# A change to a kernel

A Trainium2 kernel in raw Bass. Each change is traced through the code before it is run; then its result is given, and at the end why.

## The inputs

From the reference program:

~~~python
D_MODEL = 1024
BATCH = 1
SEQ = 512
DEPTH = 1
DEC_BATCH = 8
DEC_SEQ = 1
PAST_LEN = 1024
PAGE_SIZE = 128
LRU_WIDTH = D_MODEL // 2
LRU_BLOCKS = 8
LRU_BLOCK = LRU_WIDTH // LRU_BLOCKS
CONV_WIDTH = 4
LRU_C = 8.0
N_HEADS = 8
N_KV_HEADS = 2
HEAD_DIM = 64
Q_PER_KV = N_HEADS // N_KV_HEADS
ATTN_WIDTH = N_HEADS * HEAD_DIM
KV_WIDTH = N_KV_HEADS * HEAD_DIM
WINDOW = 128
BLOCK = 128
MIX_WIDTH = LRU_WIDTH + ATTN_WIDTH
IN_WIDTH = 2 * LRU_WIDTH + ATTN_WIDTH + 2 * KV_WIDTH
SPLITS = (LRU_WIDTH, 2 * LRU_WIDTH, 2 * LRU_WIDTH + ATTN_WIDTH, 2 * LRU_WIDTH + ATTN_WIDTH + KV_WIDTH)
N_GROUPS = 4
EXPERTS_PER_GROUP = 8
N_EXPERTS = N_GROUPS * EXPERTS_PER_GROUP
TOP_K = 2
D_EXPERT = D_MODEL // 4
DEEPNORM_ALPHA = (2.0 * DEPTH) ** 0.25
DEEPNORM_BETA = (8.0 * DEPTH) ** -0.25
LN_EPS = 1e-5
RMS_EPS = 1e-6
kernel_name = 'hymba_rglru_swa_sink_hier_moe_deepnorm_step'
~~~

The reference program's inputs, by name, type and shape:

~~~text
x_prompt: float32 [1, 512, 1024]
x_sample: float32 [8, 1, 1024]
c_prompt: float32 [1, 1024]
c_sample: float32 [8, 1024]
state_conv: float32 [1, 8, 3, 512]
state_h: float32 [1, 8, 512]
cache_k: float32 [1, 8, 128, 2, 64]
cache_v: float32 [1, 8, 128, 2, 64]
w_ada: float32 [1, 1024, 6144]
b_ada: float32 [1, 6144]
w_in: float32 [1, 1024, 1792]
conv_w: float32 [1, 4, 512]
conv_b: float32 [1, 512]
w_rg_a: float32 [1, 8, 64, 64]
b_rg_a: float32 [1, 8, 64]
w_rg_x: float32 [1, 8, 64, 64]
b_rg_x: float32 [1, 8, 64]
lru_lambda: float32 [1, 512]
sinks: float32 [1, 8]
g_lru: float32 [1, 512]
g_attn: float32 [1, 512]
w_out: float32 [1, 1024, 1024]
ln1_g: float32 [1, 1024]
ln1_b: float32 [1, 1024]
w_group: float32 [1, 1024, 4]
b_group: float32 [1, 4]
w_router: float32 [1, 4, 1024, 8]
b_router: float32 [1, 4, 8]
w_gate: float32 [1, 32, 1024, 256]
w_up: float32 [1, 32, 1024, 256]
w_down: float32 [1, 32, 256, 1024]
ln2_g: float32 [1, 1024]
ln2_b: float32 [1, 1024]
~~~

## The kernel

This version passes the check below. Parts that the changes do not touch are left out, as marked.

~~~python
import concourse.bass as bass
from concourse import mybir
from contextlib import ExitStack
F32 = mybir.dt.float32
BF16 = mybir.dt.bfloat16
I32 = mybir.dt.int32
U32 = mybir.dt.uint32
ALU = mybir.AluOpType
ACT = mybir.ActivationFunctionType
AX = mybir.AxisListType
P = 128
D = 1024
KD = D // P
T = 512
NS = 8
NT = T + NS
TT = T // P
HALF = 256
NC = NS + 1
W = 512
FW = W // P
# ... lines 22 to 24 left out
NH, NKV, HD = 8, 2, 64
G = NH // NKV
WIN = 128
NG, EPG, NE = 4, 8, 32
DE = 256
NA, NB = EPG, (NE - EPG) // 2
# ... lines 31 to 41 stand in the diff
SCALE = HD ** -0.5
# ... lines 43 to 48 left out
def build(nc, A, O):
    ctx = ExitStack()
    with ctx:
        base = (nc.sbuf_base + 63) // 64 * 64
# ... lines 53 to 60 left out
        def row(name, shape, region, off, dt=F32):
            return place(name, shape, at[region] + off, dt)
        def small(name, shape, dt=F32):
            n = 1
            for s in shape[1:]:
                n *= s
            n *= 2 if dt == BF16 else 4
            t = place(name, shape, small_at[0], dt)
            small_at[0] += (n + 31) // 32 * 32
            assert small_at[0] <= nc.sbuf_usable_end, small_at
            return t
        late_at = [27648]
        def late(name, shape, dt=F32):
            n = 4
            for d in shape[1:]:
                n *= d
            t = row(name, shape, "w", late_at[0], dt)
            late_at[0] += (n + 31) // 32 * 32
            assert late_at[0] <= size["w"]
            return t
        x_tok = row("x_tok", [P, TT + 1, D], "x", 0)
        hT = row("hT", [P, KD, NT], "h", 0)
        yT = row("yT", [P, 2 * FW, NT], "y", 0)
# ... lines 84 to 90 left out
        wrg = row("wrg", [P, 2, FW, P], "w", 21792)
# ... lines 92 to 103 stand in the diff
        ps = row("ps", [P, 2, WIN + 1], "m", 12320)
# ... lines 105 to 108 left out
        knv = row("knv", [NS, 2, P], "m", 16512)
# ... lines 110 to 116 stand in the diff
            row(f"ada_m{j}", [P, 2048], "m", 8192 * j)[:, :] for j in range(2)]
# ... lines 118 to 128 left out
        qT = row("qT", [P, FW, NT], "r", 71744)
# ... lines 130 to 139 left out
        LGT = row("LGT", [NG + NE, NT], "r", 90112)
        rs = row("rs", [P, 264], "r", 96448)
# ... lines 142 to 148 stand in the diff
        yout = row("yout", [P, 2, D], "w", 0)
        ident = small("ident", [P, P])
# ... lines 151 to 153 left out
        ones = small("ones", [P, 32])
        iota_e = small("iota_e", [P, NE])
        iota_i = small("iota_i", [P, NE], I32)
# ... lines 157 to 162 stand in the diff
        tail_in = small("tail_in", [P, FW, 20])
        sinks8 = small("sinks8", [P, 2, NH])
# ... lines 165 to 171 left out
        rT = small("rT", [P, TT + 1, 2])
        brt = small("brt", [NG + NE, 1])
# ... lines 174 to 179 stand in the diff
        rank = small("rank", [P, TT + 1, 2])
        slot = small("slot", [P, TT + 1, 2], U32)
        umax = late("umax", [P, NU])
        unum_i = late("unum_i", [P, 2, NU], I32)
        unum = late("unum", [P, NU])
        uend = late("uend", [P, NU])
# ... lines 186 to 194 stand in the diff
        cand = row("cand", [P, TT + 1, NE], "y", 13152)
# ... lines 196 to 200 left out
        rank_i = late("rank_i", [P, 2, TT + 1, 2], I32)
        shift_i = late("shift_i", [P, TT + 1, 2], I32)
# ... lines 203 to 218 stand in the diff
        h_dram = nc.dram_tensor("h_dram", (NT, D), F32).ap()
        x1_dram = nc.dram_tensor("x1_dram", (NT, D), F32).ap()
        y_dram = nc.dram_tensor("y_dram", (2 * NT, D), F32).ap()
        table = nc.dram_tensor("table", (P * NSTEP, 2), I32).ap()
        def sem(name):
            return ctx.enter_context(nc.semaphore(name))
        c_in, x_in, small_in, kv_in, brow_in, wrg_in = (sem(n) for n in ("c_in", "x_in", "small_in", "kv_in", "brow_in", "wrg_in"))
        ada_in = [sem(f"ada_in{i}") for i in range(4)]
# ... lines 227 to 235 stand in the diff
        small_ps, small_ready = sem("small_ps"), sem("small_ready")
        ada_used, m_ready, m_stored = sem("ada_used"), sem("m_ready"), sem("m_stored")
        mT_ps, mT_ready = sem("mT_ps"), sem("mT_ready")
        h_v, h_a = sem("h_v"), sem("h_a")
        win_ps, zin_ready = sem("win_ps"), sem("zin_ready")
        xc_ready, gate_ps, gate_tanh, decay_ready = sem("xc_ready"), sem("gate_ps"), sem("gate_tanh"), sem("decay_ready")
        bnorm_ready, broot_ready, lru_done, gelu_ready = sem("bnorm_ready"), sem("broot_ready"), sem("lru_done"), sem("gelu_ready")
# ... lines 243 to 246 left out
        snb_ready, sexp_done, sP_ready, sPT_ps, sPT_ready, sO_ps, sO_stored = (sem(n) for n in (
# ... lines 248 to 250 left out
        PT_ps, PT_ready, O_ps, O_stored = (sem(n) for n in ("PT_ps", "PT_ready", "O_ps", "O_stored"))
        sq_ready, ss_sum_ps, ms_ready, rs_ready, rT_ready = (sem(n) for n in (
            "sq_ready", "ss_sum_ps", "ms_ready", "rs_ready", "rT_ready"))
        yg_ready, L_ps, A_ps, L_ready, A_used = (sem(n) for n in (
            "yg_ready", "L_ps", "A_ps", "L_ready", "A_used"))
        var_ready, std_ready, norm_ready, xhat_ready, x1_ready, h2_ready = (sem(n) for n in (
            "var_ready", "std_ready", "norm_ready", "xhat_ready", "x1_ready", "h2_ready"))
        h2_stored, x1_stored = [sem("h2_stored0"), sem("h2_stored1")], sem("x1_stored")
        h2T_ps, h2T_v, h2T_a, lgT_ps, lgT_ready, lg_ps = (sem(n) for n in (
            "h2T_ps", "h2T_v", "h2T_a", "lgT_ps", "lgT_ready", "lg_ps"))
        top_ready, top_exp, hot_ready, rank_ps, rows_ready, slot_ready = (sem(n) for n in (
            "top_ready", "top_exp", "hot_ready", "rank_ps", "rows_ready", "slot_ready"))
# ... lines 263 to 272 stand in the diff
        dve_step, act_step, pool_step = sem("dve_step"), sem("act_step"), sem("pool_step")
# ... lines 274 to 278 left out
        TILES = [(t, P) for t in range(TT)] + [(TT, NS)]
# ... lines 280 to 289 left out
        def _(sp):
# ... lines 291 to 299 left out
            for n, c in enumerate(WCH):
# ... lines 301 to 303 left out
                if n == 3:
# ... lines 305 to 311 left out
                    sp.dma_start(O[6][0, :, 0:CW - 2, :], A["state_conv"][0, :, 1:CW - 1, :]).then_inc(cache_done, 16)
            def load_expert(e, to, got, got_down, parts=(True, True)):
                g, u_, d = (w[e].rearrange("p k f -> p (k f)") for w in (wg_d, wu_d, wd_d))
                if parts[0]:
                    sp.dma_start(to[:, 0:KD * DE], g).then_inc(got, 16)
                    sp.dma_start(to[:, KD * DE:GU], u_).then_inc(got, 16)
# ... lines 318 to 326 stand in the diff
                for g in range(4):
# ... lines 328 to 356 left out
            for i, t, n in MIX:
# ... lines 358 to 360 left out
                sp.dma_start(x1_dram[t * P:t * P + n, :], x_tok[0:n, t, :]).then_inc(x1_stored, 16)
# ... lines 362 to 364 left out
            sp.wait_ge(lg_ps, 1)
# ... lines 366 to 378 stand in the diff
                    parts = (half == 0, half == 1)
                    if kind == "A":
# ... lines 381 to 402 left out
        def _(pool):
            steps = [0]
            def link(ins):
                steps[0] += 1
                ins.then_inc(pool_step, 1)
                pool.wait_ge(pool_step, steps[0])
            def step(ins):
                steps[0] += 1
                ins.then_inc(pool_step, 1)
# ... lines 412 to 484 left out
            for rows_, n, got in ((mod, P, None), (smod, NS, smod_in)):
# ... lines 486 to 489 left out
                pool.tensor_tensor(rows_[0:n, 1, :], rows_[0:n, 1, :], mod[0:n, 3, :], ALU.mult).then_inc(rows_ready, 1)
# ... lines 491 to 500 stand in the diff
            for t, n in TILES:
                for c in range(2):
                    pool.indirect_dma_start(table[:, :], bass.IndirectOffsetOnAxis(ap=slot[0:n, t, c:c + 1], axis=0),
                                            pair_id[0:n, t, c, :], None, bounds_check=P * NSTEP - 1,
                                            oob_is_err=False).then_inc(tab_done, 16)
# ... lines 506 to 508 left out
            pool.dma_start(idx_all[:, :, :], table.rearrange("(p s) w -> p s w", s=NSTEP)).then_inc(idx_in, 16)
            pool.wait_ge(idx_in, 16)
            def counted(*values):
# ... lines 512 to 563 stand in the diff
            def link(ins):
                steps[0] += 1
                ins.then_inc(act_step, 1)
                act.wait_ge(act_step, steps[0])
            act.wait_ge(c_in, 32)
            act.activation(csil[:, :], crow[:, :], ACT.Silu).then_inc(csil_ready, 1)
# ... lines 570 to 659 left out
            def exps(b):
# ... lines 661 to 663 left out
                for h in range(NH):
                    act.activation(Pm[b % 3][:, h, keys], Pm[b % 3][:, h, keys], ACT.Exp, scale=SCALE,
                                   bias=nb[:, b % 2, h:h + 1], accum_out=sums[:, b % 2, h:h + 1]).then_inc(exp_done, 1)
            def pt_count(b):
                return 0 if b == 0 else 2 + 4 * (b - 1)
            def evacuate_PT(b):
                first = pt_count(b)
                kbs = (0, 1) if b else (1,)
                for n, (kb, kv) in enumerate((kb, kv) for kv in range(NKV) for kb in kbs):
                    act.wait_ge(PT_ps, first + n + 1)
# ... lines 674 to 688 stand in the diff
                act.wait_ge(L_ps, i + 1)
                if i >= 2:
                    act.wait_ge(h2_ready, i - 1)
                for c in range(2):
                    src = B[c][:, :] if t < TT else B[7][32 * c:32 * c + n, :]
                    act.activation(u[0:n, i % 2, c * 512:(c + 1) * 512], src, ACT.Copy, scale=rT[0:n, t, 0:1]).then_inc(L_ready, 1)
# ... lines 695 to 712 left out
            act.activation(gt[:, 1, :, :], gt[:, 0, :, :], ACT.Exp).then_inc(top_exp, 1)
# ... lines 714 to 752 stand in the diff
            def link(ins):
                steps[0] += 1
                ins.then_inc(dve_step, 1)
                dve.wait_ge(dve_step, steps[0])
            def step(ins):
                steps[0] += 1
                ins.then_inc(dve_step, 1)
            def settle():
                dve.wait_ge(dve_step, steps[0])
# ... lines 762 to 921 left out
            def store_O(b):
# ... lines 923 to 930 stand in the diff
                            step(i)
            for b in range(TT + 2):
# ... lines 933 to 938 left out
# ... lines 939 to 953 stand in the diff
                        dve.tensor_scalar(yT[:, f, :], yT[:, f, :], par[:, 32 + f:33 + f], None, ALU.mult).then_inc(yg_ready, 1)
                if b >= 2:
                    store_O(b - 2)
                if b == 3:
# ... lines 958 to 965 stand in the diff
# ... lines 966 to 971 left out
            def layer_norm_stats(src, n, i):
                for c in range(2):
                    step(dve.bn_stats(bn[0:n, c, :], src[:, c * 512:(c + 1) * 512]))
                settle()
                link(dve.bn_aggr(mv[0:n, :], bn[0:n, :, :].rearrange("p a b -> p (a b)")))
                dve.tensor_scalar(st1[0:n, 0:1], mv[0:n, 1:2], LN_EPS, None, ALU.add).then_inc(var_ready, 1)
                dve.wait_ge(std_ready, i + 1)
                link(dve.reciprocal(st1[0:n, 2:3], st1[0:n, 1:2]))
                dve.scalar_tensor_tensor(out=st1[0:n, 3:4], in0=mv[0:n, 0:1], scalar=-1.0, in1=st1[0:n, 2:3],
                                         op0=ALU.mult, op1=ALU.mult).then_inc(norm_ready, 1)
# ... lines 982 to 1100 left out
            step(dve.tensor_reduce(sunit[:, 0, :], past[:, :, 0:NA], AX.X, ALU.add))
            link(dve.tensor_reduce(sunit[:, 1, :], past[:, :, NA:NU], AX.X, ALU.add))
# ... lines 1103 to 1165 stand in the diff
            pe.wait_ge(csil_ready, 1)
# ... lines 1167 to 1301 left out
            def weigh(b):
# ... lines 1303 to 1305 left out
                for kv in range(NKV):
                    pe.wait_ge(P_ready if kv else Pv_ready, G * (b + 1))
                    for kb in kbs:
                        if first + n >= 2:
                            pe.wait_ge(PT_ready, first + n - 1)
                        for g in range(G):
                            last = pe.transpose(B[4 + n % 2][:, g * P:(g + 1) * P],
                                                Pm[b % 3][:, kv * G + g, kb * P:(kb + 1) * P], ident[:, :])
                        last.then_inc(PT_ps, 1)
# ... lines 1315 to 1320 stand in the diff
                        last = pe.matmul(B[6][64 * kv:64 * kv + 64, :], vtok[:, b - 1 + kb, 64 * kv:64 * kv + 64],
                                         PT[:, kb, kv, :], start=(kb == kbs[0]), stop=(kb == 1))
# ... lines 1323 to 1334 left out
            for b in range(NS):
                pe.matmul(B[5][:, 32 * b:32 * b + 32], knv[:, 1, :], pnd[:, b // 4, 32 * (b % 4):32 * (b % 4) + 32], start=True, stop=False)
                last = pe.matmul(B[5][:, 32 * b:32 * b + 32], vc[:, b, :], psT[:, b // 4, 32 * (b % 4):32 * (b % 4) + 32],
# ... lines 1338 to 1344 stand in the diff
                if b + 2 < TT:
# ... lines 1346 to 1353 left out
            pe.wait_ge(yg_ready, FW)
            pe.wait_ge(wout_in, 16)
            first_lru_part(0)
# ... lines 1357 to 1376 stand in the diff
                            pe.wait_ge(A_used if g else L_ready, 2 * (i if i < TT else i - 1))
# ... lines 1378 to 1402 left out
            def logits(bank, c0, cn):
# ... lines 1404 to 1409 stand in the diff
                if i < TT - 1:
# ... lines 1411 to 1429 left out
            for t in range(TT + 1):
                for t2 in range(t):
# ... lines 1432 to 1468 stand in the diff
                            pe.wait_ge(dA_in[a], need_a)
                            pe.wait_ge(dB_in[b], need_b)
                            for k in range(2):
                                for c in range(2):
                                    dn = GU + k * D + c * 512
                                    for g, w in enumerate(lanes(a, b)):
                                        last = pe.matmul(B[5 + c][32 * g:32 * g + 32, :], zT[:, k, 32 * g:32 * g + 32],
# ... lines 1476 to 1489 stand in the diff
                if t >= 2:
# ... lines 1491 to 1502 left out
def kernel(**inputs):
# ... lines 1504 to 1507 left out
    arrays, A, O = {}, {}, []
# ... lines 1509 to 1511 left out
        A[name] = nc.dram_tensor(f"in_{name}", a.shape, mybir.dt.from_np(a.dtype), kind="ExternalInput").ap()
    for i, shape in enumerate(_OUTS):
        O.append(nc.dram_tensor(f"out_{i}", shape, F32, kind="ExternalOutput").ap())
# ... lines 1515 to 1517 left out
~~~

## The check

Each version is built for the chip and then run in the instruction-level simulator with its race detector on. The run must end, and the outputs must be finite and agree with the reference within bounds. A version can fail by a data race, a semaphore race, a deadlock, NaN or inf, wrong values, a read of memory that it has not written, or a refusal by the build. The simulator fills memory that was never written with NaN and refuses most reads of bytes that still belong to an earlier tile.

## Change 1, to the kernel above

~~~diff
--- before.py
+++ after.py
@@ -31,11 +31,9 @@
 NU = NA + NB
 WA, WB = 64, 32
 MAXSTEP = max((2 * NT + (WA - 1) * NA) // WA, (2 * NT + (WB - 1) * NB) // WB)
-RING = 2
-AHEAD = 2
-TURNS = (MAXSTEP + RING - 1) // RING
-MINTURNS = max(NA, NB) // RING
-NSTEP = RING * TURNS + RING
+MINSTEP = max(NA, NB)
+NSTEP = MAXSTEP + 1
+ABUF, BBUF = 2, 2
 ALPHA = 2.0 ** 0.25
 LN_EPS = 1e-5
 RMS_EPS = 1e-6
@@ -92,12 +90,12 @@
         m_sb = row("m_sb", [P, 2, 512], "w", 25888)
         gel = row("gel", [P, FW, NT], "w", 0)
         wout = row("wout", [P, KD, D], "w", 0)
-        X = row("X", [P, RING, D], "w", 0)
-        XT = row("XT", [P, 2, KD, P], "w", 16384)
+        X = row("X", [P, D], "y", 0)
+        XT = row("XT", [P, KD, P], "y", 8192)
         silu_g = row("silu_g", [P, DE], "w", 24576)
         z = row("z", [P, DE], "w", 25600)
         zT = row("zT", [P, 2, P], "w", 26624)
-        yo = row("yo", [P, RING, D], "y", 0)
+        yo = row("yo", [P, D], "y", 4096)
         kc = row("kc", [P, NS, P], "m", 0)
         kbT = row("kbT", [P, NS, WIN + 1], "m", 4096)
         vc = row("vc", [P, NS, P], "m", 8224)
@@ -110,7 +108,7 @@
         klast = row("klast", [P, P], "m", 17536)
         tails = row("tails", [20, FW, P], "m", 18048)
         mod = row("mod", [P, 5, D], "m", 0)
-        sq = row("sq", [P, 2 * FW, NT], "h", 0)
+        sq = row("sq", [P, FW, NT], "h", 0)
         smod = row("smod", [NS, 4, D], "h", 0)
         ada = row("ada", [P, 4, 2048], "r", 0)
         first = [ada[:, j, :] for j in range(4)] + [row(f"ada_w{j}", [P, 2048], "w", 8192 * j)[:, :] for j in range(2)] + [
@@ -142,7 +140,7 @@
         gb = row("gb", [P, D], "r", 67584)
         EXW = 2 * KD * DE + 2 * D
         GU = 2 * KD * DE
-        wA = [row("wA0", [P, 1, EXW], "r", 0), row("wA1", [P, 1, EXW], "r", 4 * EXW)]
+        wA = [row("wA0", [P, EXW], "r", 0), row("wA1", [P, EXW], "r", 4 * EXW)]
         wB = [row("wB0", [P, 2, EXW], "x", 0), row("wB1", [P, 2, EXW], "r", 8 * EXW)]
         yy = row("yy", [P, TT + 1, 2, D], "r", 0)
         wdiag = row("wdiag", [P, TT + 1, 2, P], "r", 65536)
@@ -157,6 +155,7 @@
         pair_id = small("pair_id", [P, TT + 1, 2, 2], I32)
         bsel = small("bsel", [P, 2, NS])
         par = small("par", [P, 40])
+        gA = small("gA", [P, G])
         stT = small("stT", [P, FW, 32])
         sp4 = small("sp4", [P, 2, FW])
         spt = small("spt", [P, 6, FW])
@@ -174,6 +173,8 @@
         bn = small("bn", [P, 2, 6])
         mv = small("mv", [P, 2])
         st1 = small("st1", [P, 4])
+        st2 = small("st2", [P, TT + 1, 4])
+        eps2 = small("eps2", [P, 1])
         hot = small("hot", [P, TT + 1, NE], BF16)
         wt = small("wt", [P, TT + 1, 2])
         oh = small("oh", [P, TT + 1, 2, NE])
@@ -186,9 +187,9 @@
         uend_i = late("uend_i", [P, NU], I32)
         ubase = late("ubase", [P, NE])
         base_of = late("base_of", [P, TT + 1, 2])
-        sgrid_i = row("sgrid_i", [P, NSTEP], "y", 0, I32)
-        sgrid = row("sgrid", [P, NSTEP], "y", 512)
-        past = row("past", [P, NSTEP, NU], "y", 4096)
+        sgrid_i = row("sgrid_i", [P, NSTEP], "y", 4096, I32)
+        sgrid = row("sgrid", [P, NSTEP], "y", 4608)
+        past = row("past", [P, NSTEP, NU], "y", 5120)
         ohb = row("ohb", [P, (TT + 1) * 2, NE], "y", 10496)
         LG = row("LG", [P, TT + 1, NG + NE], "y", 11776)
         le = row("le", [P, TT + 1, NE], "y", 12512)
@@ -203,16 +204,16 @@
         wide = late("wide", [P, TT + 1, 2])
         unit_i = late("unit_i", [P, 2, NSTEP], I32)
         round_i = late("round_i", [P, 2, NSTEP], I32)
-        odd_i = late("odd_i", [P, 2, NSTEP], I32)
+        place_i = late("place_i", [P, 2, NSTEP], I32)
         arm_i = late("arm_i", [P, NSTEP], I32)
         wneed = late("wneed", [P, 2, NSTEP], I32)
         steps_i = late("steps_i", [P, 1], I32)
         steps_f = late("steps_f", [P, 1])
-        more_i = late("more_i", [P, 2, 2 * RING], I32)
-        more = late("more", [P, 2 * RING])
+        ends_f = late("ends_f", [P, 2])
+        ends_i = late("ends_i", [P, 2], I32)
         idx_all = late("idx_all", [P, NSTEP, 2], I32)
-        gidx = late("gidx", [P, RING], I32)
-        sidx = late("sidx", [P, RING], I32)
+        gidx = late("gidx", [P, 1], I32)
+        sidx = late("sidx", [P, 1], I32)
         mark = small("mark", [P, 1])
         B = [ctx.enter_context(nc.psum_tensor(f"B{i}", [P, 512], F32)) for i in range(8)]
         m_dram = nc.dram_tensor("m_dram", (NC, 6, D), F32).ap()
@@ -227,9 +228,8 @@
         ada2_in = [sem(f"ada2_in{i}") for i in range(4)]
         win_in = [sem(f"win_in{i}") for i in range(3)]
         wout_in, mod_in, smod_in, lnp_in, wr_in = (sem(n) for n in ("wout_in", "mod_in", "smod_in", "lnp_in", "wr_in"))
-        wA_in, wB_in = ada_in[0:2], ada_in[2:4]
-        dA_in, dB_in = [sem(f"dA_in{i}") for i in range(2)], [sem(f"dB_in{i}") for i in range(2)]
-        ADA = 32
+        wA_in, wB_in = [sem(f"wA_in{i}") for i in range(ABUF)], [sem(f"wB_in{i}") for i in range(BBUF)]
+        dA_in, dB_in = [sem(f"dA_in{i}") for i in range(ABUF)], [sem(f"dB_in{i}") for i in range(BBUF)]
         consts, kz_zero = sem("consts"), sem("kz_zero")
         csil_ready, cT_ps, cT_ready = sem("csil_ready"), sem("cT_ps"), sem("cT_ready")
         xT_ps, xT_v, xT_a, xs_ps = sem("xT_ps"), sem("xT_v"), sem("xT_a"), sem("xs_ps")
@@ -263,10 +263,10 @@
         tab_init, tab_done, count_ps, steps_ready = (sem(n) for n in (
             "tab_init", "tab_done", "count_ps", "steps_ready"))
         idx_in, idx_ready = sem("idx_in"), sem("idx_ready")
-        X_in = [sem(f"X_in{j}") for j in range(RING)]
+        X_in = sem("X_in")
         XT_ps, XT_v, XT_a, gu_ps, silu_done, z_ready, zT_ps, zT_ready, y_ps, y_v, y_a = (sem(n) for n in (
             "XT_ps", "XT_v", "XT_a", "gu_ps", "silu_done", "z_ready", "zT_ps", "zT_ready", "y_ps", "y_v", "y_a"))
-        y_out = [sem(f"y_out{j}") for j in range(RING)]
+        y_out = sem("y_out")
         experts_done, yy_in, out_ready, out_done = sem("experts_done"), [sem(f"yy_in{i}") for i in range(TT + 1)], sem("out_ready"), [sem("out_done0"), sem("out_done1")]
         wdiag_ready, ysum_ps, gated = (sem(n) for n in ("wdiag_ready", "ysum_ps", "gated"))
         state_done, cache_done = sem("state_done"), sem("cache_done")
@@ -318,9 +318,9 @@
                 if parts[1]:
                     sp.dma_start(to[:, GU:EXW], d).then_inc(got_down, 32)
             def load_a(i, parts=(True, True)):
-                load_expert(i, wA[i % 2][:, 0, :], wA_in[i % 2], dA_in[i % 2], parts)
+                load_expert(i, wA[i % ABUF], wA_in[i % ABUF], dA_in[i % ABUF], parts)
             def load_b(i, q, parts=(True, True)):
-                load_expert(NA + 2 * i + q, wB[i % 2][:, q, :], wB_in[i % 2], dB_in[i % 2], parts)
+                load_expert(NA + 2 * i + q, wB[i % BBUF][:, q, :], wB_in[i % BBUF], dB_in[i % BBUF], parts)
             md = m_dram.rearrange("i a n -> i (a n)")
             def store_modulation(r, rows_):
                 sp.wait_ge(m_ready, 2 * r)
@@ -366,13 +366,13 @@
             sp.wait_ge(h2_stored[0], 16 * (TT // 2 + 1))
             sp.wait_ge(h2_stored[1], 16 * (TT // 2))
             load_b(1, 0)
-            sp.wait_ge(X_in[AHEAD - 1], 16)
+            sp.wait_ge(X_in, 16)
             load_b(1, 1)
             for n, a in ((3, "ln2_g"), (4, "ln2_b")):
                 sp.dma_start(mod[:, n, :], A[a].broadcast_to((P, D))).then_inc(lnp_in, 16)
             sp.wait_ge(steps_ready, 1)
             for kind, i in LOADS:
-                before = (i - 2) if kind == "A" else NA + i - 2
+                before = (i - ABUF) if kind == "A" else NA + i - BBUF
                 last_step = sp.value_load(uend_i[0:1, before:before + 1], min_val=1, max_val=MAXSTEP)
                 for half, done in enumerate((gu_ps, y_ps)):
                     sp.wait_ge(done, last_step)
@@ -491,10 +491,8 @@
             pool.wait_ge(tab_init, 16)
             pool.wait_ge(L_ps, TT + 1)
             pool.wait_ge(A_ps, TT)
-            step(pool.memset(X[:, :, :], 0.0))
-            step(pool.iota(sgrid_i[:, :], pattern=[[1, NSTEP]], base=0, channel_multiplier=0))
-            link(pool.iota(more_i[:, 0, :], pattern=[[AHEAD, 2], [-1, RING]], base=RING - 1, channel_multiplier=0))
-            step(pool.tensor_copy(more[:, :], more_i[:, 0, :]))
+            step(pool.memset(X[:, :], 0.0))
+            link(pool.iota(sgrid_i[:, :], pattern=[[1, NSTEP]], base=0, channel_multiplier=0))
             link(pool.tensor_copy(sgrid[:, :], sgrid_i[:, :]))
             pool.memset(mark[:, :], 0.0).then_inc(rows_ready, 1)
             pool.wait_ge(slot_ready, 1)
@@ -512,52 +510,36 @@
                 values = [v if isinstance(v, int) else pool.to_reg(v) for v in values]
                 pool.wait_ge(tab_init, 16)
                 return values if len(values) > 1 else values[0]
-            def gather(j, s, n):
-                pool.tensor_copy(gidx[:, j:j + 1], idx_all[:, bass.ds(s, 1), 0]).then_inc(idx_ready, 1)
+            def gather(s, n):
+                pool.tensor_copy(gidx[:, :], idx_all[:, bass.ds(s, 1), 0]).then_inc(idx_ready, 1)
                 pool.wait_ge(idx_ready, counted(n + 1))
-                pool.indirect_dma_start(X[:, j, :], None, h_dram[:, :],
-                                        bass.IndirectOffsetOnAxis(ap=gidx[:, j:j + 1], axis=0),
-                                        bounds_check=NT - 1, oob_is_err=False).then_inc(X_in[j], 16)
-            def scatter(j, s):
+                pool.indirect_dma_start(X[:, :], None, h_dram[:, :], bass.IndirectOffsetOnAxis(ap=gidx[:, :], axis=0),
+                                        bounds_check=NT - 1, oob_is_err=False).then_inc(X_in, 16)
+            def scatter(s):
                 outputs = counted(s + 2)
                 pool.wait_ge(y_v, outputs)
                 pool.wait_ge(y_a, outputs)
-                pool.tensor_copy(sidx[:, j:j + 1], idx_all[:, bass.ds(s, 1), 1]).then_inc(idx_ready, 1)
-                pool.wait_ge(idx_ready, counted(AHEAD + 2 * s + 2))
-                pool.indirect_dma_start(y_dram[:, :], bass.IndirectOffsetOnAxis(ap=sidx[:, j:j + 1], axis=0),
-                                        yo[:, j, :], None, bounds_check=2 * NT - 1,
-                                        oob_is_err=False).then_inc(y_out[j], 16)
-            def one(i, j):
-                s = RING * i + j
+                pool.tensor_copy(sidx[:, :], idx_all[:, bass.ds(s, 1), 1]).then_inc(idx_ready, 1)
+                pool.wait_ge(idx_ready, counted(2 * s + 3))
+                pool.indirect_dma_start(y_dram[:, :], bass.IndirectOffsetOnAxis(ap=sidx[:, :], axis=0),
+                                        yo[:, :], None, bounds_check=2 * NT - 1, oob_is_err=False).then_inc(y_out, 16)
+            def one(s):
                 pool.wait_ge(XT_ps, counted(2 * s + 2))
-                gather((j + AHEAD) % RING, s + AHEAD, AHEAD + 2 * s)
-                scatter(j, s)
-            for s in range(AHEAD):
-                gather(s, s, s)
-            for j in range(RING):
-                one(0, j)
-            with pool.Fori(1, MINTURNS) as i:
-                for j in range(RING):
-                    one(i, j)
+                gather(s + 1, 2 * s + 1)
+                scatter(s)
+            gather(0, 0)
+            one(0)
+            with pool.Fori(1, MINSTEP) as s:
+                one(s)
             pool.wait_ge(steps_ready, 1)
-            nsteps = pool.value_load(steps_i[0:1, 0:1], min_val=RING * MINTURNS, max_val=MAXSTEP)
-            with pool.Fori(MINTURNS, TURNS) as i:
-                for j in range(RING):
-                    with pool.If(nsteps > RING * i + j):
-                        one(i, j)
-            ends = [pool.value_load(more_i[0:1, 0, j:j + 1], min_val=16 * MINTURNS, max_val=16 * (TURNS + 2)) for j in range(2 * RING)]
-            for j in range(RING):
-                pool.wait_ge(y_out[j], ends[j])
-                pool.wait_ge(X_in[j], ends[RING + j])
+            nsteps = pool.value_load(steps_i[0:1, 0:1], min_val=MINSTEP, max_val=MAXSTEP)
+            with pool.Fori(MINSTEP, MAXSTEP) as s:
+                with pool.If(nsteps > s):
+                    one(s)
+            ends = [pool.value_load(ends_i[0:1, j:j + 1], min_val=16 * MINSTEP, max_val=16 * (MAXSTEP + 1)) for j in range(2)]
+            pool.wait_ge(y_out, ends[0])
+            pool.wait_ge(X_in, ends[1])
             pool.tensor_tensor(mark[:, :], mark[:, :], mark[:, :], ALU.add).then_inc(experts_done, 1)
-            pool.wait_ge(lnp_in, 96)
-            for t, n in TILES[:TT]:
-                f = yy[0:n, t, 0, :]
-                pool.wait_ge(xhat_ready, TT + 2 + t)
-                link(pool.tensor_tensor(f, f, mod[0:n, 3, :], ALU.mult))
-                if t >= 2:
-                    pool.wait_ge(out_done[t % 2], 16 * (t // 2))
-                pool.tensor_tensor(yout[0:n, t % 2, :], f, mod[0:n, 4, :], ALU.add).then_inc(out_ready, 1)
         @block.scalar
         def _(act):
             steps = [0]
@@ -674,15 +656,17 @@
                     if b and n == 0:
                         act.wait_ge(O_ps, b)
                     act.activation(PT[:, kb, kv, :], B[4 + n % 2][:, :], ACT.Copy).then_inc(PT_ready, 1)
+            def squares(b):
+                act.wait_ge(O_stored, 2 * (b + 1))
+                act.activation(qT[:, :, b * P:(b + 1) * P], B[6][:, :].rearrange("p (g q) -> p g q", q=P), ACT.Square).then_inc(sq_ready, 1)
             for b in range(TT + 1):
                 if b < TT:
                     exps(b)
+                if b >= 2:
+                    squares(b - 2)
                 if b >= 1:
                     evacuate_PT(b - 1)
-            act.wait_ge(sO_stored, 2)
-            act.wait_ge(O_stored, 2 * TT)
-            for f in range(FW, 2 * FW):
-                act.activation(sq[:, f, :], yT[:, f, :], ACT.Square).then_inc(sq_ready, 1)
+            squares(TT - 1)
             act.wait_ge(ms_ready, 1)
             act.activation(rs[:, :], rs[:, :], ACT.Sqrt).then_inc(rs_ready, 1)
             def mixer_out(i, t, n):
@@ -714,39 +698,36 @@
             act.wait_ge(top_ready, 2)
             act.activation(col[:, 5, :], col[:, 4, :], ACT.Exp).then_inc(top_exp, 1)
             act.activation(st1[:, 1:2], st1[:, 0:1], ACT.Copy).then_inc(y_a, 1)
-            def copy_XT(s, n):
+            def copy_XT(n):
                 act.wait_ge(XT_ps, 2 * n + 2)
-                act.activation(XT[:, s % 2, 4:8, :], B[1][:, :].rearrange("p (k m) -> p k m", m=P), ACT.Copy).then_inc(XT_a, 1)
-            def one(i, j, first):
-                n = RING * i + j
+                act.activation(XT[:, 4:8, :], B[1][:, :].rearrange("p (k m) -> p k m", m=P), ACT.Copy).then_inc(XT_a, 1)
+            def one(n, first):
                 act.wait_ge(gu_ps, n + 1)
-                act.activation(silu_g[:, :], B[2 + j % 2][:, 0:DE], ACT.Silu).then_inc(silu_done, 1)
+                act.activation(silu_g[:, :], B[2][:, 0:DE], ACT.Silu).then_inc(silu_done, 1)
                 act.wait_ge(zT_ps, n + 1)
                 act.activation(zT[:, :, :], B[4][:, 0:2 * P].rearrange("p (k m) -> p k m", m=P), ACT.Copy).then_inc(zT_ready, 1)
-                copy_XT(j + 1, n + 1)
+                copy_XT(n + 1)
                 act.wait_ge(y_ps, n + 1)
                 if not first:
-                    act.wait_ge(y_out[j], 16 * i)
-                act.activation(yo[:, j, 512:D], B[6][:, :], ACT.Copy).then_inc(y_a, 1)
-            copy_XT(0, 0)
-            for j in range(RING):
-                one(0, j, True)
-            with act.Fori(1, MINTURNS) as i:
-                for j in range(RING):
-                    one(i, j, False)
-            nsteps = act.value_load(steps_i[0:1, 0:1], min_val=RING * MINTURNS, max_val=MAXSTEP)
-            with act.Fori(MINTURNS, TURNS) as i:
-                for j in range(RING):
-                    with act.If(nsteps > RING * i + j):
-                        one(i, j, False)
-            def xhat2(t, n):
+                    act.wait_ge(y_out, 16 * n)
+                act.activation(yo[:, 512:D], B[6][:, :], ACT.Copy).then_inc(y_a, 1)
+            copy_XT(0)
+            one(0, True)
+            with act.Fori(1, MINSTEP) as n:
+                one(n, False)
+            nsteps = act.value_load(steps_i[0:1, 0:1], min_val=MINSTEP, max_val=MAXSTEP)
+            with act.Fori(MINSTEP, MAXSTEP) as n:
+                with act.If(nsteps > n):
+                    one(n, False)
+            def row_stats(t, n):
+                f, spare = yy[0:n, t, 0, :], yy[0:n, t, 1, :]
                 act.wait_ge(var_ready, TT + 2 + t)
-                act.activation(st1[0:n, 1:2], st1[0:n, 0:1], ACT.Sqrt).then_inc(std_ready, 1)
-                act.wait_ge(norm_ready, TT + 2 + t)
-                act.activation(yy[0:n, t, 0, :], yy[0:n, t, 0, :], ACT.Identity, scale=st1[0:n, 2:3],
-                               bias=st1[0:n, 3:4]).then_inc(xhat_ready, 1)
-            for t in range(TT + 1):
-                xhat2(*TILES[t])
+                link(act.activation(spare, f, ACT.Copy, accum_out=st2[0:n, t, 0:1]))
+                link(act.activation(st2[0:n, t, 1:2], st2[0:n, t, 0:1], ACT.Copy, scale=-1.0 / D))
+                link(act.activation(spare, f, ACT.Square, bias=st2[0:n, t, 1:2], accum_out=st2[0:n, t, 0:1]))
+                act.activation(st2[0:n, t, 2:3], st2[0:n, t, 0:1], ACT.Sqrt, scale=1.0 / D, bias=eps2[0:n, :]).then_inc(std_ready, 1)
+            for t, n in TILES:
+                row_stats(t, n)
         @block.vector
         def _(dve):
             steps = [0]
@@ -923,8 +904,9 @@
                 dve.wait_ge(O_ps, b + 1)
                 for kv in range(NKV):
                     for half in range(2):
-                        i = dve.tensor_copy(yT[64 * half:64 * half + 64, FW + 2 * kv:FW + 2 * kv + 2, b * P:(b + 1) * P],
-                                            B[6][64 * kv:64 * kv + 64, :].rearrange("p (g q) -> p g q", q=P)[:, half::2, :])
+                        i = dve.tensor_tensor(yT[64 * half:64 * half + 64, FW + 2 * kv:FW + 2 * kv + 2, b * P:(b + 1) * P],
+                                              B[6][64 * kv:64 * kv + 64, :].rearrange("p (g q) -> p g q", q=P)[:, half::2, :],
+                                              gA[64 * kv:64 * kv + 64, half::2].rearrange("p (g q) -> p g q", q=1).broadcast_to((HD, 2, P)), ALU.mult)
                         if half:
                             i.then_inc(O_stored, 1)
                         else:
@@ -939,15 +921,26 @@
                 if 1 <= b <= TT:
                     denominators(b - 1)
                 if b == 1:
+                    for kv in range(NKV):
+                        for half in range(2):
+                            step(dve.tensor_copy(gA[HD * kv:HD * kv + HD, half::2],
+                                                 par[HD * half:HD * half + HD, 32 + FW + 2 * kv:32 + FW + 2 * kv + 2]))
+                    settle()
                     dve.wait_ge(sO_ps, 1)
                     for kv in range(NKV):
                         for half in range(2):
-                            i = dve.tensor_copy(yT[64 * half:64 * half + 64, FW + 2 * kv:FW + 2 * kv + 2, T:NT].rearrange("p i b -> p b i"),
-                                                B[5][64 * kv:64 * kv + 64, 0:NS * 32].rearrange("p (b h) -> p b h", h=32)[:, :, kv * G + half:(kv + 1) * G:2])
+                            heads = B[5][64 * kv:64 * kv + 64, 0:NS * 32].rearrange("p (b h) -> p b h", h=32)[:, :, kv * G + half:(kv + 1) * G:2]
+                            i = dve.tensor_tensor(yT[64 * half:64 * half + 64, FW + 2 * kv:FW + 2 * kv + 2, T:NT].rearrange("p i b -> p b i"), heads,
+                                                  gA[64 * kv:64 * kv + 64, half::2].rearrange("p (b g) -> p b g", b=1).broadcast_to((HD, NS, 2)), ALU.mult)
                             if half:
                                 i.then_inc(sO_stored, 1)
                             else:
                                 step(i)
+                    for kv in range(NKV):
+                        heads = B[5][64 * kv:64 * kv + 64, 0:NS * 32].rearrange("p (b h) -> p b h", h=32)[:, :, kv * G:(kv + 1) * G]
+                        dve.tensor_copy(qT[64 * kv:64 * kv + 64, :, T:NT].rearrange("p g b -> p b g"), heads).then_inc(sO_stored, 1)
+                    dve.wait_ge(sO_stored, 4)
+                    link(dve.tensor_tensor(qT[:, :, T:NT], qT[:, :, T:NT], qT[:, :, T:NT], ALU.mult))
                 if b == 2:
                     dve.wait_ge(sq_ready, FW)
                     for f in range(FW):
@@ -958,8 +951,6 @@
                     modulation(2)
             dve.wait_ge(ss_sum_ps, 1)
             dve.tensor_scalar(rs[:, :], B[4][:, 0:264], 1.0 / W, RMS_EPS, ALU.mult, ALU.add).then_inc(ms_ready, 1)
-            for f in range(FW, 2 * FW):
-                dve.tensor_scalar(yT[:, f, :], yT[:, f, :], par[:, 32 + f:33 + f], None, ALU.mult).then_inc(yg_ready, 1)
             dve.wait_ge(rs_ready, 1)
             dve.reciprocal(rs[:, :], rs[:, :]).then_inc(rs_ready, 1)
             dve.wait_ge(ss_sum_ps, 2)
@@ -1103,63 +1094,70 @@
             step(dve.tensor_scalar(unit_i[:, 0, :], sunit[:, 0, :], float(NA - 1), None, ALU.min))
             link(dve.tensor_scalar(unit_i[:, 1, :], sunit[:, 1, :], float(NB - 1), None, ALU.min))
             step(dve.tensor_scalar(round_i[:, :, :], unit_i[:, :, :], 1, None, ALU.arith_shift_right))
-            link(dve.tensor_scalar(odd_i[:, :, :], unit_i[:, :, :], 1, None, ALU.bitwise_and))
-            step(dve.scalar_tensor_tensor(out=arm_i[:, :], in0=odd_i[:, 0, :], scalar=2.0, in1=odd_i[:, 1, :],
+            link(dve.tensor_scalar(place_i[:, :, :], unit_i[:, :, :], 1, None, ALU.bitwise_and))
+            step(dve.scalar_tensor_tensor(out=arm_i[:, :], in0=place_i[:, 0, :], scalar=float(BBUF), in1=place_i[:, 1, :],
                                           op0=ALU.mult, op1=ALU.add))
             step(dve.tensor_scalar(wneed[:, 0, :], round_i[:, 0, :], 32.0, 32.0, ALU.mult, ALU.add))
             step(dve.tensor_scalar(wneed[:, 1, :], round_i[:, 1, :], 64.0, 64.0, ALU.mult, ALU.add))
             link(dve.tensor_tensor(steps_f[:, :], uend[:, NA - 1:NA], uend[:, NU - 1:NU], ALU.max))
             step(dve.tensor_copy(steps_i[:, :], steps_f[:, :]))
-            link(dve.tensor_scalar(more_i[:, 1, :], more[:, :], steps_f[:, 0:1], None, ALU.add))
-            link(dve.tensor_scalar(more_i[:, 1, :], more_i[:, 1, :], 1, None, ALU.arith_shift_right))
-            link(dve.tensor_scalar(more_i[:, 0, :], more_i[:, 1, :], 16.0, None, ALU.mult))
+            step(dve.tensor_scalar(ends_f[:, 0:1], steps_f[:, :], 16.0, None, ALU.mult))
+            link(dve.tensor_scalar(ends_f[:, 1:2], steps_f[:, :], 16.0, 16.0, ALU.mult, ALU.add))
+            step(dve.tensor_copy(ends_i[:, :], ends_f[:, :]))
             step(dve.memset(mark[:, :], 0.0))
             dve.memset(st1[:, 2:3], 0.0).then_inc(steps_ready, 1)
             dve.memset(st1[:, 3:4], 0.0).then_inc(y_v, 1)
             dve.wait_ge(steps_ready, 1)
-            def copy_XT(s, n):
+            def copy_XT(n):
                 dve.wait_ge(XT_ps, 2 * n + 1)
-                dve.tensor_copy(XT[:, s % 2, 0:4, :], B[0][:, :].rearrange("p (k m) -> p k m", m=P)).then_inc(XT_v, 1)
-            def one(i, j, first):
-                n = RING * i + j
+                dve.tensor_copy(XT[:, 0:4, :], B[0][:, :].rearrange("p (k m) -> p k m", m=P)).then_inc(XT_v, 1)
+            def one(n, first):
                 dve.wait_ge(silu_done, n + 1)
-                if not (first and j == 0):
+                if not first:
                     dve.wait_ge(zT_ps, n)
-                dve.tensor_tensor(z[:, :], silu_g[:, :], B[2 + j % 2][:, DE:2 * DE], ALU.mult).then_inc(z_ready, 1)
-                copy_XT(j + 1, n + 1)
+                dve.tensor_tensor(z[:, :], silu_g[:, :], B[2][:, DE:2 * DE], ALU.mult).then_inc(z_ready, 1)
+                copy_XT(n + 1)
                 dve.wait_ge(y_ps, n + 1)
                 if not first:
-                    dve.wait_ge(y_out[j], 16 * i)
-                dve.tensor_copy(yo[:, j, 0:512], B[5][:, :]).then_inc(y_v, 1)
-            copy_XT(0, 0)
-            for j in range(RING):
-                one(0, j, True)
-            with dve.Fori(1, MINTURNS) as i:
-                for j in range(RING):
-                    one(i, j, False)
-            nsteps = dve.value_load(steps_i[0:1, 0:1], min_val=RING * MINTURNS, max_val=MAXSTEP)
-            with dve.Fori(MINTURNS, TURNS) as i:
-                for j in range(RING):
-                    with dve.If(nsteps > RING * i + j):
-                        one(i, j, False)
+                    dve.wait_ge(y_out, 16 * n)
+                dve.tensor_copy(yo[:, 0:512], B[5][:, :]).then_inc(y_v, 1)
+            copy_XT(0)
+            one(0, True)
+            with dve.Fori(1, MINSTEP) as n:
+                one(n, False)
+            nsteps = dve.value_load(steps_i[0:1, 0:1], min_val=MINSTEP, max_val=MAXSTEP)
+            with dve.Fori(MINSTEP, MAXSTEP) as n:
+                with dve.If(nsteps > n):
+                    one(n, False)
             for t, n in TILES:
                 for c in range(2):
                     dve.tensor_scalar(wdiag[0:n, t, c, 0:n], ident[0:n, 0:n], wt[0:n, t, c:c + 1], None, ALU.mult).then_inc(wdiag_ready, 1)
+            step(dve.memset(eps2[:, :], LN_EPS))
             dve.wait_ge(lnp_in, 96)
-            for t, n in TILES:
+            def gated_sum(t, n):
                 f = yy[0:n, t, 0, :]
                 for c in range(2):
                     dve.wait_ge(ysum_ps, 2 * t + c + 1)
                     gate = mod[:, 0, c * 512:(c + 1) * 512] if t < TT else smod[0:NS, 3, c * 512:(c + 1) * 512]
                     dve.tensor_tensor(f[:, c * 512:(c + 1) * 512], B[2 * (t % 2) + c][0:n, :], gate, ALU.mult).then_inc(gated, 1)
                 dve.wait_ge(gated, 2 * (t + 1))
-                link(dve.scalar_tensor_tensor(out=f, in0=x_tok[0:n, t, :], scalar=ALPHA, in1=f, op0=ALU.mult, op1=ALU.add))
-                layer_norm_stats(f, n, TT + 1 + t)
-            dve.wait_ge(xhat_ready, 2 * (TT + 1))
-            link(dve.tensor_tensor(f, f, mod[0:NS, 3, :], ALU.mult))
-            dve.wait_ge(out_done[0], 16 * (TT // 2))
-            dve.wait_ge(out_ready, TT)
-            dve.tensor_tensor(yout[0:NS, 0, :], f, mod[0:NS, 4, :], ALU.add).then_inc(out_ready, 1)
+                settle()
+                dve.scalar_tensor_tensor(out=f, in0=x_tok[0:n, t, :], scalar=ALPHA, in1=f, op0=ALU.mult, op1=ALU.add).then_inc(var_ready, 1)
+            def scaled(t, n):
+                f = yy[0:n, t, 0, :]
+                dve.wait_ge(std_ready, TT + 2 + t)
+                link(dve.reciprocal(st2[0:n, t, 3:4], st2[0:n, t, 2:3]))
+                link(dve.scalar_tensor_tensor(out=f, in0=f, scalar=st2[0:n, t, 1:2], in1=mod[0:n, 3, :],
+                                              op0=ALU.add, op1=ALU.mult))
+                if t >= 2:
+                    dve.wait_ge(out_done[t % 2], 16 * (t // 2))
+                dve.scalar_tensor_tensor(out=yout[0:n, t % 2, :], in0=f, scalar=st2[0:n, t, 3:4], in1=mod[0:n, 4, :],
+                                         op0=ALU.mult, op1=ALU.add).then_inc(out_ready, 1)
+            for t, n in TILES:
+                gated_sum(t, n)
+                if t:
+                    scaled(*TILES[t - 1])
+            scaled(*TILES[TT])
         @block.tensor
         def _(pe):
             pe.wait_ge(consts, 2)
@@ -1315,6 +1313,7 @@
                         n += 1
                 if b:
                     pe.wait_ge(O_stored, 2 * b)
+                    pe.wait_ge(sq_ready, FW + b)
                 pe.wait_ge(PT_ready, first + n)
                 for kb in kbs:
                     for kv in range(NKV):
@@ -1338,7 +1337,7 @@
                                  start=False, stop=True)
             last.then_inc(sO_ps, 1)
             pe.wait_ge(m_ready, 2)
-            pe.wait_ge(sO_stored, 2)
+            pe.wait_ge(sO_stored, 4)
             for b in range(TT):
                 if b < 3:
                     modulation(range(2 * KD + (0, 4, 6)[b], 2 * KD + (4, 6, 8)[b]))
@@ -1357,20 +1356,18 @@
             pe.wait_ge(PT_ready, pt_count(TT))
             for f in range(FW):
                 for g in range(2):
-                    pe.wait_ge(sq_ready, 4 * g + f + 1 if g == 0 else 2 * FW)
+                    pe.wait_ge(sq_ready, f + 1 if g == 0 else FW + TT)
+                    if g:
+                        pe.wait_ge(O_stored, 2 * TT)
                     for h in range(2):
                         j = 2 * g + h
-                        last = pe.matmul(B[4][32 * j:32 * j + 32, 0:264], ones[:, :], sq[:, 4 * g + f, h * HALF:h * HALF + 264],
+                        last = pe.matmul(B[4][32 * j:32 * j + 32, 0:264], ones[:, :], (sq, qT)[g][:, f, h * HALF:h * HALF + 264],
                                          start=(f == 0), stop=(f == FW - 1))
             last.then_inc(ss_sum_ps, 1)
             first_lru_part(1)
-            pe.wait_ge(rs_ready, 2)
-            for c in range(2):
-                pe.transpose(B[5][:, c * P:(c + 1) * P], rs[:, c * P:(c + 1) * P], ident[:, :])
-            pe.transpose(B[5][0:NS, 2 * P:3 * P], rs[:, 2 * P:2 * P + NS], ident[:, :]).then_inc(ss_sum_ps, 1)
             def project_out(i, t, n, groups=(0, 1)):
                 if t == 0:
-                    pe.wait_ge(yg_ready, 2 * FW)
+                    pe.wait_ge(O_stored, 2 * TT)
                 if t < TT:
                     for g in groups:
                         if i:
@@ -1404,6 +1401,10 @@
                 for k in range(KD):
                     last = pe.matmul(B[bank][0:NG + NE, 0:cn], wr[:, k, :], h2T[:, k, c0:c0 + cn], start=(k == 0), stop=(k == KD - 1))
                 last.then_inc(lgT_ps, 1)
+            pe.wait_ge(rs_ready, 2)
+            for c in range(2):
+                pe.transpose(B[5][:, c * P:(c + 1) * P], rs[:, c * P:(c + 1) * P], ident[:, :])
+            pe.transpose(B[5][0:NS, 2 * P:3 * P], rs[:, 2 * P:2 * P + NS], ident[:, :]).then_inc(ss_sum_ps, 1)
             project_out(*MIX[0], groups=(1,))
             for i in range(1, TT):
                 project_out(*MIX[i])
@@ -1432,37 +1433,36 @@
                     pe.matmul(B[7][:, t * NE:(t + 1) * NE], ones_bf[:, :], hot[:, t2, :], start=(t2 == 0), stop=False)
                 last = pe.matmul(B[7][:, t * NE:(t + 1) * NE], tri[:, :], hot[:, t, :], start=(t == 0), stop=True)
             last.then_inc(rank_ps, 1)
-            def transpose_X(j, i, half):
+            def transpose_X(half):
                 for k in range(4 * half, 4 * half + 4):
-                    last = pe.transpose(B[half][:, (k % 4) * P:(k % 4 + 1) * P], X[:, j, k::KD], ident[:, :])
+                    last = pe.transpose(B[half][:, (k % 4) * P:(k % 4 + 1) * P], X[:, k::KD], ident[:, :])
                 last.then_inc(XT_ps, 1)
             def lanes(a, b):
-                return [wA[a][:, 0, :], wA[a][:, 0, :], wB[b][:, 0, :], wB[b][:, 1, :]]
-            def one(i, j):
-                n = RING * i + j
-                arm = pe.value_load(arm_i[0:1, bass.ds(n, 1)], min_val=0, max_val=3)
-                need_a = pe.value_load(wneed[0:1, 0, bass.ds(n, 1)], min_val=32, max_val=16 * NA)
+                return [wA[a], wA[a], wB[b][:, 0, :], wB[b][:, 1, :]]
+            def one(n):
+                arm = pe.value_load(arm_i[0:1, bass.ds(n, 1)], min_val=0, max_val=ABUF * BBUF - 1)
+                need_a = pe.value_load(wneed[0:1, 0, bass.ds(n, 1)], min_val=32, max_val=16 * NA + 16)
                 need_b = pe.value_load(wneed[0:1, 1, bass.ds(n, 1)], min_val=64, max_val=32 * NB)
-                for a in range(2):
-                    for b in range(2):
-                        with pe.If(arm == 2 * a + b):
+                for a in range(ABUF):
+                    for b in range(BBUF):
+                        with pe.If(arm == BBUF * a + b):
                             pe.wait_ge(XT_v, n + 1)
                             pe.wait_ge(XT_a, n + 1)
-                            pe.wait_ge(wA_in[a], need_a + ADA)
-                            pe.wait_ge(wB_in[b], need_b + ADA)
+                            pe.wait_ge(wA_in[a], need_a)
+                            pe.wait_ge(wB_in[b], need_b)
                             for k in range(KD):
                                 for g, w in enumerate(lanes(a, b)):
                                     gu = w[:, 0:GU].rearrange("p (c k f) -> p c k f", c=2, k=KD)
-                                    last = pe.matmul(B[2 + j % 2][32 * g:32 * g + 32, :], XT[:, j % 2, k, 32 * g:32 * g + 32],
+                                    last = pe.matmul(B[2][32 * g:32 * g + 32, :], XT[:, k, 32 * g:32 * g + 32],
                                                      gu[:, :, k, :], start=(k == 0), stop=(k == KD - 1))
                             last.then_inc(gu_ps, 1)
-                            pe.wait_ge(X_in[(j + 1) % RING], 16 * i + 16 + (16 if j == RING - 1 else 0))
-                            transpose_X((j + 1) % RING, i, 0)
+                            pe.wait_ge(X_in, 16 * n + 32)
+                            transpose_X(0)
                             pe.wait_ge(z_ready, n + 1)
                             for k in range(2):
                                 last = pe.transpose(B[4][:, k * P:(k + 1) * P], z[:, k::2], ident[:, :])
                             last.then_inc(zT_ps, 1)
-                            transpose_X((j + 1) % RING, i, 1)
+                            transpose_X(1)
                             pe.wait_ge(zT_ready, n + 1)
                             pe.wait_ge(y_v, n + 1)
                             pe.wait_ge(y_a, n + 1)
@@ -1476,14 +1476,13 @@
                                                          w[:, dn:dn + 512], start=(k == 0), stop=(k == 1))
                             last.then_inc(y_ps, 1)
             pe.wait_ge(steps_ready, 1)
-            pe.wait_ge(X_in[0], 16)
-            transpose_X(0, 0, 0)
-            transpose_X(0, 0, 1)
-            nsteps = pe.value_load(steps_i[0:1, 0:1], min_val=RING * MINTURNS, max_val=MAXSTEP)
-            with pe.Fori(0, TURNS) as i:
-                for j in range(RING):
-                    with pe.If(nsteps > RING * i + j):
-                        one(i, j)
+            pe.wait_ge(X_in, 16)
+            transpose_X(0)
+            transpose_X(1)
+            nsteps = pe.value_load(steps_i[0:1, 0:1], min_val=MINSTEP, max_val=MAXSTEP)
+            with pe.Fori(0, MAXSTEP) as n:
+                with pe.If(nsteps > n):
+                    one(n)
             pe.wait_ge(wdiag_ready, 2 * (TT + 1))
             for t, n in TILES:
                 pe.wait_ge(yy_in[t], 48 if t < 4 else 32)
~~~

### Trace

1. Diff in order.
 - Constants: RING and AHEAD go; MINSTEP, ABUF and BBUF arrive, and NSTEP changes.
 - X and yo become single tiles at y 0 and y 4096; XT is single at y 8192.
 - sq is halved; wA loses a dimension; gA, st2 and eps2 are added.
 - sgrid_i, sgrid and past move to y 4096, 4608 and 5120.
 - ends_f and ends_i replace more; gidx and sidx get one column.
 - wA_in and wB_in become their own semaphores and ADA goes; X_in and y_out are single.
 - SP: load calls and one X_in wait.
 - Pool: single-buffer gather/scatter; the final output work is removed.
 - ACT: attention squares go from B[6] into qT; row_stats is new.
 - DVE: gA is folded into the O stores; decode squares are written to qT; the final norm is new.
 - PE: sq_ready, sO_stored and O_stored waits; one-bank expert loop.

2. Constants. NT=520, NA=8, NB=12. (1040+504)//64=24 and (1040+372)//32=44, so MAXSTEP=44, NSTEP=45, MINSTEP=12. The last step, 43, gathers index 44, the last of idx_all.

3. Does the y layout collide? past ends at 5120+45·20·4=8720, below ohb at 10496. X is 0..4096, yo 4096..8192, XT 8192..12288, over past, ohb and part of LG. Pool's memset of X follows `pool.wait_ge(L_ps, TT + 1)` and `pool.wait_ge(A_ps, TT)`, so the projections' reads of yT are over. gather(0) may run while DVE still reads past, but at disjoint bytes. XT's first write needs XT_ps, and PE transposes only after steps_ready, which DVE raises behind its routing work. yo is later still. Whether a hidden y row lies between is not printed.

4. X for steps 0, 1 and 43. PE's two initial transposes bring XT_ps to 2. Pool one(0) waits for 2, then gathers row 1; PE one(0) waits X_in≥32. In general Pool waits 2s+2 and PE waits 16n+32; at 43 these are 88 and 704, and gather 44 supplies 704. Only one gather is in flight, so the full count really means landed data, which the Trainium skill's DMA page requires of shared completion semaphores.

5. Are gidx and sidx overwritten under a DMA? gather(s+1) follows XT_ps≥2s+2, which followed PE's wait on gather s. scatter(s) waits y_v and y_a ≥s+2, and those copies waited y_out≥16s, so scatter s-1 has landed. idx_ready: gather 0 makes 1, gather 1 waits 2, scatter 0 waits 3, matching 2s+2 and 2s+3.

6. Expert PSUM and XT. gu(n) reads XT; copies of n+1 wait XT_ps 2n+3 and 2n+4, raised behind gu(n) on PE. B[2] is rewritten by gu(n+1) only after z_ready n+1, which itself followed silu_done. B[4] has zT_ready; B[5] and B[6] have y_v and y_a ≥n+1, with both starting at 1 from the st1 instructions. B[0] and B[1] have XT_v and XT_a. Each edge holds in a middle trip as in the first.

7. Weights. Each wA load adds 16+16=32, and wneed starts at 32, so the old 32 offset from ada_in vanishes correctly. B adds two q loads, 64 per round; the sixth round is 384=32·NB. The bound for A, 144, exceeds the greatest value, 128.

8. End counts. nsteps scatters give 16·steps and nsteps+1 gathers give 16·steps+16; ends_f computes exactly these after linked steps_f. ends_i precedes the steps_ready increment on DVE.

9. Head gains. gA[64kv+d, 2i+half] is par[64half+d, 36+2kv+i]. Output row 64half+d of tile FW+2kv+i comes from head column half+2i at partition 64kv+d. These agree. The broadcast shapes are (64,2,128) and (64,8,2), matching outputs. settle() follows the gA copies. Each multiply has one PSUM and one SBUF tensor, within the one-PSUM-input limit of the Trainium skill's PSUM page.

10. qT as squares storage. squares(b) waits O_stored 2(b+1), so the PE scores of block b are finished, and DVE no longer reads B[6]. weigh(b) overwrites B[6] only after sq_ready FW+b. The decode columns are written after sO_ps. sO_stored receives 2+2=4, and both DVE and PE wait 4. The in-place multiply follows that wait. Other hidden readers of qT are not printed.

11. Can sq_ready mix its two producers? DVE waits sq_ready≥FW in trip b=2, before store_O(0); squares(0) needs O_stored 2. Hence the LRU squares always come first, and FW+b counts only ACT's increments beyond them.

12. Could PE and ACT lock? squares(0) sits after exps(2) in ACT's trip 2. The printed `if b + 2 < TT:` puts the block-2 score work in PE trip 0, before weigh(1) asks for FW+1. evacuate_PT(0) ran in ACT trip 1, so O_ps 1 and O_stored 2 can come. weigh(1) transposes may run while squares(0) waits, and evacuate_PT(1) follows. The pattern repeats to squares(3), after the loop. No cycle appears in the printed part.

13. Root sums. PE waits sq_ready FW+TT and O_stored 2·TT. qT spans 4·520 columns, read as 0:264 and 256:520. The squares are of unscaled O, as the old sq was. project_out waits O_stored, now that the scaling is inside the store; yg_ready is needed only to FW.

14. Final norm. var_ready has TT+1 earlier counts, so TT+2+t matches one increment per tile; std_ready likewise. spare is yy[t,1], already consumed because gated_sum awaited both ysum_ps halves. Copy's accumulator gives the sum; Square with bias −mean gives the centred sum; Sqrt adds eps2. Does st2 need initialising? The printed exps writes rotating accumulator outputs `sums[:, b % 2, ...]` in the same form, and link separates each write from its use. eps2 was written on DVE before var_ready.

15. Output. (f−mean)·gain, then times the reciprocal plus mod[4], equals the former formula. scaled waits std_ready after ACT's reads of f. Tile 2 waits out_done[0]≥16, tile 4 waits 32. out_ready still totals 5, in tile order. yout in w 0..8192 no longer shares with X.

16. Space: small grows by 32+96+32=160 bytes; late is neutral. The totals are unprintable from these lines. Semaphores grow by two net.

17. The riskiest new access is ACT's read of B[6] into qT; `pe.wait_ge(sq_ready, FW + b)` closes the bank and O_stored closes the qT reads. No fault was met; the forecast is a pass, with hidden qT readers and hidden y rows as the remaining risk.

Verdict before the run: it passes the check (chance of passing: 77 in 100).

### Result

The version passed the check.

## Why change 1 passed

A near version failed with a data race:

~~~text
RaceCondition: Single-core race (core 0)
READ(sgrid_i_163) without proper synchronization with prior op WRITE(sgrid_i_163) which is Pool instruction #88, but this READ is only synchronized with Pool instructions through #85.
Prior Instruction I-728 :  PL Iota out=[dt.int32@sgrid_i_163_set:[[45, 128], [1, 45]]] pattern=[[1, 45]] base=0 channel_multiplier=0  update:S[pool_step]++1
Current Instruction I-729 :  PL TensorCopy out=[dt.float32@sgrid_164_set:[[45, 128], [1, 45]]] in=[dt.int32@sgrid_i_163_set:[[45, 128], [1, 45]]]  update:S[pool_step]++1
~~~

From that version to this one:

~~~diff
--- before.py
+++ after.py
@@ -493,5 +493,5 @@
             pool.wait_ge(A_ps, TT)
             step(pool.memset(X[:, :], 0.0))
-            step(pool.iota(sgrid_i[:, :], pattern=[[1, NSTEP]], base=0, channel_multiplier=0))
+            link(pool.iota(sgrid_i[:, :], pattern=[[1, NSTEP]], base=0, channel_multiplier=0))
             link(pool.tensor_copy(sgrid[:, :], sgrid_i[:, :]))
             pool.memset(mark[:, :], 0.0).then_inc(rows_ready, 1)
~~~

The place that could most easily break is Pool's index grid. `sgrid_i` is written by `pool.iota(...)` and read by the very next Pool instruction, `pool.tensor_copy(sgrid[:, :], sgrid_i[:, :])`. The passing version issues the iota through `link`, which increments `pool_step` and then runs `pool.wait_ge(pool_step, steps[0])`. The copy therefore starts only once the iota has completed.

The near version used `step`, which increments without waiting. Its message names exactly this pair: Iota I-728 writes `sgrid_i_163`, and TensorCopy I-729 reads it, "only synchronized with Pool instructions through #85", while the iota is #88.

In the kernel before change 1 the iota of `sgrid_i` was also a bare `step`. The `link` on the following iota of `more_i` waited for the whole count, so it covered `sgrid_i` too. Change 1 deletes that iota, and moves the link onto the one that remains.

The rule comes from the message and the code: program order on Pool does not stand in for a wait on the producer's semaphore. The GPSIMD skill page agrees in asking for a wait when another Q7 core wrote the partitions. Here both operands cover the same 128 partitions, so that page does not show stale data on a chip; that was not run.

The trace in hindsight. The forecast was right, but the trace did not reach the deciding place. Step 3 took up this Pool block only for address overlap and X's earlier readers; no step traces the iota-to-copy pair or the `link` that orders it. Step 17 named ACT's read of `B[6]` into `qT` instead.

One false step: 4, which gives 704 for PE's wait at step 43 and for what gather 44 supplies. 16·43+32 is 720, and 45 gathers of 16 supply 720, so the pairing itself holds. Step 16's "Semaphores grow by two net" is true: wA_in and wB_in add four; X_in and y_out each drop from two to one, so the net is 4−2=2, which holds.

Steps 3, 10 and 16 rest partly on left-out lines (y rows, `qT` readers, space totals). The pass settles the y rows and the `qT` readers for the simulator's check only.

To carry over. When a change deletes a Pool instruction whose `link` wait also covered an earlier `step`, check that each remaining producer and its next reader on Pool still have a semaphore wait between them.
